# A change to a kernel

A Trainium2 kernel in Tile. Each change is traced through the code before it is run; then its result is given, and at the end why.

## The reference

~~~python
import numpy as np
def setup_inputs():
    return {
        "x": np.random.randn(8192, 8192).astype(np.float32),
        "k": 1,
    }
def reference(x: np.ndarray, k: int) -> np.ndarray:
    return np.rot90(x, k)
import numpy as _np_drawn
_drawn = setup_inputs
def setup_inputs():
    _np_drawn.random.seed(146725708)
    return _drawn()
~~~

## The kernel

This version passes the check below.

~~~python
import copy
import concourse.bass as bass
import concourse.tile as tile
from concourse import mybir
P = 128
R = 1024
T = R // P
W = 4096
G = 4
J = W // (G * P)
CH = G * P
F = G * R
SLOTS = T * J - 1
Q = 32
BY_DVE = 3
BY_POOL = 7
LAST_DVE = 6
LAST_POOL = 6
LAST_PE = [0, 1, 3, 5, 7]
BY_PE = [0, 4]
EARLY = range(T + 2)
BOTH = EARLY[-4:]
END = T
H = 2
LAND = 2
OUTS = 3
LINE = 1024
START = [1, 0, 2, 1, 0, 2, 1, 0]
TURN = [[1, 2, 0, 1, 0, 2, 1, 0], [2, 1, 0, 2, 0, 1, 2, 0]]
TIGHT = 4
HEAD = 224
def whole_reads(nc):
    for fn in nc.m.functions:
        for block in fn.blocks:
            for n, ins in enumerate(block.instructions):
                if not isinstance(ins, mybir.InstDMACopy):
                    continue
                src = ins.ins[0]
                ap = [list(d) for d in src.ap]
                if len(ap) == 3 and ap[2][0] == 1 and ap[1][0] == ap[2][1]:
                    ap = [ap[0], [1, 1], [1, ap[1][1] * ap[2][1]]]
                    block.instructions[n] = copy.replace(
                        ins,
                        ins=[copy.replace(src, ap=ap)],
                        ant_dge_precooked=False,
                    )
class Rows:
    def __init__(self, x, top, few, cols):
        self.x, self.top, self.few, self.cols = x, top, few, cols
    def at(self, shift):
        if isinstance(shift, int):
            return self.x[self.top + shift : self.top + shift + P, self.cols][self.few, :]
        return self.x[bass.ds(self.top + shift, P), self.cols]
    def key(self):
        return (str(self.few), str(self.cols))
def key_of(v):
    if isinstance(v, bass.AP):
        return (v.tensor.name, v.offset, str(list(v.ap)))
    if isinstance(v, Rows):
        return v.key()
    return str(v)
class Op:
    def __init__(self, name, args, kwargs):
        self.name, self.args, self.kwargs, self.inc = name, args, kwargs, None
    def then_inc(self, sem, n=1):
        assert self.inc is None
        self.inc = (sem, n)
    def key(self):
        if self.name == "wait_ge":
            return (self.name, str(self.args[0]))
        named = sorted((k, key_of(v)) for k, v in self.kwargs.items())
        return (self.name, [key_of(v) for v in self.args], named, str(self.inc))
    def run(self, e, shift=0, value=None):
        if self.name == "wait_ge":
            e.wait_ge(self.args[0], self.args[1] if value is None else value)
            return
        kwargs = {k: v.at(shift) if isinstance(v, Rows) else v for k, v in self.kwargs.items()}
        i = getattr(e, self.name)(*self.args, **kwargs)
        if self.inc:
            i.then_inc(*self.inc)
class Program:
    def __init__(self):
        self.parts, self.now = {}, None
    def part(self, kk):
        self.now = self.parts.setdefault(kk, [])
    def __getattr__(self, name):
        def record(*args, **kwargs):
            op = Op(name, args, kwargs)
            self.now.append(op)
            return op
        return record
    def play(self, nc, e, first=None, times=0):
        span = range(first, first + 2 * times) if times else range(0)
        for kk, ops in self.parts.items():
            if kk not in span:
                for op in ops:
                    op.run(e)
            elif kk == first:
                self.loop(nc, e, first, times)
    def loop(self, nc, e, first, times):
        turns = [
            [op for kk in (first + 2 * i, first + 2 * i + 1) for op in self.parts[kk]]
            for i in range(times)
        ]
        for i, ops in enumerate(turns):
            assert len(ops) == len(turns[0]), (str(e.engine), i, len(ops), len(turns[0]))
            for a, b in zip(ops, turns[0]):
                assert a.key() == b.key(), (str(e.engine), i, a.key(), b.key())
        with nc.Fori(1, times + 1, engines=[e.engine]) as i:
            passed = nc.alloc_semaphore("passed") if e is nc.gpsimd else None
            waited = False
            for ops in zip(*turns):
                op = ops[0]
                if waited and op.name != "wait_ge" and passed is not None:
                    e.sem_inc(passed, 1)
                waited = op.name == "wait_ge"
                if op.name == "wait_ge":
                    n = [o.args[1] for o in ops]
                    step = n[1] - n[0]
                    assert n == [n[0] + k * step for k in range(times)]
                    assert n[0] > 0 and step >= 0
                    op.run(e, value=i * step + (n[0] - step) if step else n[0])
                    continue
                left = [v.top for o in ops for v in o.kwargs.values() if isinstance(v, Rows)]
                if left:
                    step = left[1] - left[0]
                    assert left == [left[0] + k * step for k in range(times)]
                    op.run(e, shift=i * step - step)
                else:
                    op.run(e)
def slot(kk, t, j):
    return t * J + j if kk % 2 == 0 else j * J + t
def kernel_body(tc: tile.TileContext, x: bass.AP, k: bass.AP, out: bass.AP):
    nc = tc.nc
    assert k == 1, f"only k=1 supported, got {k}"
    nc.at_finalize(whole_reads)
    N, M = x.shape
    dt = x.dtype
    macros = [(r0, c0) for r0 in range(0, N, R) for c0 in range(0, M, W)]
    KK = len(macros)
    n_out = KK * J
    n_load = KK * T
    assert T == J
    outs = [(kk, range(T), [j]) for kk in range(KK - 1) for j in range(J)]
    wide = T // END
    for t in range(0, T, END):
        outs.append((KK - 1, range(t, t + END), range(wide)))
    outs += [(KK - 1, range(T), [j]) for j in range(wide, J)]
    assert len(outs) == n_out
    outs = [(*o, [(j, g * P) for j in reversed(o[2]) for g in range(G)]) for o in outs]
    def by_pe(kk):
        if kk == 0:
            return list(range(J))
        if kk == KK - 1:
            return LAST_PE
        return BY_PE if kk < KK - 2 else [*range(0, J, 2), J - 1]
    def mixed(kk, j):
        return j == 0 and 0 < kk < KK - 1
    def whole(kk, t):
        return [j for j in by_pe(kk) if t == T - 1 or not mixed(kk, j)]
    def in_quadrants(kk, t, j):
        return j not in whole(kk, t)
    both = [mixed(kk, js[0]) for kk, _, js, _ in outs]
    moved = [in_quadrants(kk, 0, js[0]) for kk, _, js, _ in outs]
    FIRST = [n_out - J, n_out - J + 1]
    parts, evicted, seen = {}, {}, 0
    for n, (kk, ts, js, blocks) in enumerate(outs):
        if moved[n] and not both[n]:
            continue
        rows = len(ts) * P
        end = len(blocks) * rows
        ends = [F // H, F - CH, F] if kk < KK - 1 else [F // H, end]
        if kk < KK - 1 and js[0] == J - 1:
            ends = [F // H, F // H + rows, F]
        spans = [range(lo, hi, P) for lo, hi in zip([0, *ends], ends)]
        halves = [(i + (kk == KK - 1)) % H for i in range(len(spans))]
        order = [seen + i for i in range(len(spans))]
        if n in FIRST:
            tiles = [range(T // 2), range(T // 2, T)]
            if n == FIRST[0]:
                tiles = [range(T // 2), range(T // 2, T - 1), [T - 1]]
            spans = [[g * rows + t * P for g in range(G) for t in few] for few in tiles]
            halves = [1, 0, 0][: len(spans)]
            order = [seen, seen + 1, seen + 3] if n == FIRST[0] else [seen - 1, seen + 1]
        elif both[n]:
            spans = [[g * rows + (T - 1) * P for g in range(G)]]
        elif kk < KK - 1 and js[0] == 0:
            tiles = [range(T // 2), range(T // 2, T - 1), [T - 1]]
            spans = [[g * rows + t * P for g in range(G) for t in few] for few in tiles]
        parts[n] = []
        for span, h, k in zip(spans, halves, order):
            cols = [
                f
                for f in span
                if kk == KK - 1 or js[0] < J - 1 or ts[f % rows // P] < T - 1
            ]
            parts[n].append((k, h, tuple(cols)))
            evicted[k] = seen
            seen += 1
    def moved_until(n):
        return sum(moved[: n + 1])
    def turned_until(n):
        return sum(len(parts[i]) for i in range(n + 1) if i in parts)
    head = nc.alloc_sbuf_tensor("head", [P, HEAD], dt)
    ident, scratch = head[:, :P], head[:, P : P + 1]
    bufs = [nc.alloc_sbuf_tensor(f"buf{i}", [P, F], dt) for i in range(LAND + OUTS)]
    ring = nc.alloc_sbuf_tensor("ring", [P, SLOTS * CH], dt)
    for b in bufs:
        assert nc.lookup_mloc(b).addr % LINE == 0
    ps = [
        nc.alloc_psum_tensor(f"ps{h}", [P, F // H], mybir.dt.float32)
        for h in range(H)
    ]
    corner = ps[1][:, F // H - CH :]
    s_id = nc.alloc_semaphore("s_id")
    s_land = [nc.alloc_semaphore(f"s_land{i}") for i in range(LAND + OUTS)]
    s_store = [nc.alloc_semaphore(f"s_store{i}") for i in range(LAND + OUTS)]
    s_rev = nc.alloc_semaphore("s_rev")
    s_half = nc.alloc_semaphore("s_half")
    s_ev = nc.alloc_semaphore("s_ev")
    s_corner = nc.alloc_semaphore("s_corner")
    s_freed = nc.alloc_semaphore("s_freed")
    s_act = nc.alloc_semaphore("s_act")
    s_dve = nc.alloc_semaphore("s_dve")
    s_pool = nc.alloc_semaphore("s_pool")
    def load_buf(m):
        if m < T:
            return m % (LAND + OUTS)
        return LAND + 2 if m == T else (m - T - 1) % LAND
    def out_buf(n):
        e = n - (KK * J - J)
        if e < 0:
            return LAND + (START if n < J else TURN[n // J % 2])[n % J]
        ends = [load_buf(n_load - 2)]
        ends += [LAND + OUTS - 1, load_buf(n_load - 1)]
        ends += [LAND + i for i in reversed(range(OUTS - 1))]
        return ends[e % len(ends)]
    def once(e):
        seen = {}
        def wait(sem, n):
            if seen.get(sem, 0) < n:
                seen[sem] = n
                e.wait_ge(sem, n)
        return wait
    def room_for(wait, n):
        b = out_buf(n)
        stores = [i for i in range(n) if out_buf(i) == b]
        loads = [i for i in range(n_load) if load_buf(i) == b]
        if stores:
            wait(s_store[b], 16 * len(stores))
        elif loads:
            taken(wait, loads[-1])
    def tight(n):
        return J <= n < n_out - J and n % J == TIGHT
    def taken(wait, m):
        kk, t = divmod(m, T)
        wait(s_rev, max(rev[m, j] for j in range(J)))
        if t == T - 1 and kk < KK - 1:
            wait(s_corner, kk + 1)
    def strides(js, unit):
        for n in range(len(js), 0, -1):
            if len(js) % n:
                continue
            step = js[1] - js[0] if n > 1 else 1
            jump = js[n] - js[0] if n < len(js) else 0
            if js == [js[0] + i * jump + k * step for i in range(len(js) // n) for k in range(n)]:
                return [[jump * unit, len(js) // n]] * (n < len(js)) + [[step * unit, n]]
    def split(js):
        while js:
            n = max(n for n in range(1, len(js) + 1) if strides(js[:n], 1))
            yield js[:n]
            js = js[n:]
    pieces, rev = {}, {}
    done = 0
    for m in range(n_load):
        kk, t = divmod(m, T)
        here = whole(kk, t)
        rest = [j for j in range(J) if j not in here]
        if kk == KK - 1:
            got = [here, rest] if t < T - 1 else [here[:1], here[1:-1], rest, here[-1:]]
        elif t < T - 1:
            got = [here, rest]
        else:
            inner = [j for j in here if 0 < j < J - 1]
            got = [here[:1], [j for j in rest if j < J - 1], [J - 1], inner]
        got = [part for js in got for part in split(js)]
        pieces[m] = got
        for js in got:
            done += 1
            for j in js:
                rev[m, j] = done
    def at(v, first, dims):
        return bass.AP(
            tensor=v.tensor, offset=v[:, first : first + 1].offset, ap=[v.ap[0], *dims]
        )
    def landed(b, js):
        return at(bufs[b][:], (js[0] + 1) * CH - 1, [*strides(js, CH), [-1, CH]])
    def chunk(kk, t, js):
        if (kk, t, js[0]) == (KK - 1, T - 1, J - 1):
            return at(ring[:], 0, [[CH, 1], [1, CH]])
        places = [slot(kk, t, j) for j in js]
        assert max(places) < SLOTS
        return at(ring[:], places[0] * CH, [*strides(places, CH), [1, CH]])
    def moves(n, share):
        kk, ts, (j,), _ = outs[n]
        rows = len(ts) * P
        ends = (0, J - 1) if both[n] else (J - 1,)
        places = [slot(kk, t, j) for t in ts if t < T - 1 or j not in ends]
        ((step, tiles),) = strides(places, CH)
        for a, q in share:
            yield (
                at(
                    bufs[out_buf(n)][q * Q : q * Q + Q, :],
                    a * Q,
                    [[rows, G], [P, tiles], [1, Q]],
                ),
                at(
                    ring[a * Q : a * Q + Q, :],
                    places[0] * CH + q * Q,
                    [[P, G], [step, tiles], [1, Q]],
                ),
            )
    pairs = [(a, q) for a in range(P // Q) for q in range(P // Q)]
    def shares(n):
        d, g = (BY_DVE, BY_POOL) if n < n_out - J else (LAST_DVE, LAST_POOL)
        return pairs[:d], pairs[d : d + g], pairs[d + g :]
    def load(e, m, queue):
        r0, c0 = macros[m // T]
        b = load_buf(m)
        rows = slice(0, P)
        if m in BOTH:
            rows = slice(0 if queue is nc.scalar else 1, P, 2)
        r = r0 + m % T * P
        e.dma_start(
            out=bufs[b][rows, :], in_=Rows(x, r, rows, slice(c0, c0 + W))
        ).then_inc(s_land[b], 16)
    def queues(m):
        if m in BOTH:
            return [nc.scalar, nc.sync]
        return [nc.sync if m in EARLY and m % 2 else nc.scalar]
    def load_in_turn(e, m, queue):
        if queue not in queues(m):
            return
        last = [i for i in range(m) if load_buf(i) == load_buf(m)]
        taken(e.wait_ge, last[-1])
        load(e, m, queue)
    def landings(m):
        return 16 * sum(1 + (i in BOTH) for i in range(m + 1) if load_buf(i) == load_buf(m))
    def turned_in(n):
        kk, _, (j,), _ = outs[n]
        return rev[kk * T + T - 1 - (j == J - 1 or both[n]), j]
    with tc.tile_critical():
        for m in range(LAND + OUTS):
            for e in queues(m):
                program = Program()
                program.part(-1)
                load(program, m, e)
                program.play(nc, e)
    tc.close()
    tc.compile()
    def by_gpsimd(e):
        e.part(-1)
        e.memset(ident, 0.0).then_inc(s_id, 1)
        e.wait_ge(s_id, 1)
        e.affine_select(
            out=ident,
            in_=ident,
            compare_op=mybir.AluOpType.not_equal,
            fill=1.0,
            base=0,
            pattern=[[-1, P]],
            channel_multiplier=1,
        ).then_inc(s_id, 1)
        wait = once(e)
        for n, (kk, _, js, _) in enumerate(outs):
            e.part(kk)
            if moved[n]:
                room_for(wait, n)
                wait(s_rev, turned_in(n))
                share = shares(n)[1]
                for c, (to, of) in enumerate(moves(n, share)):
                    if c == len(share) - 1:
                        wait(s_act, moved_until(n))
                        wait(s_dve, moved_until(n))
                    i = e.tensor_copy(out=to, in_=of)
                i.then_inc(s_pool, 1)
    def by_sync(e):
        e.part(-1)
        wait = once(e)
        for m in EARLY[LAND + OUTS :]:
            load_in_turn(e, m, nc.sync)
        for n, (kk, ts, js, blocks) in enumerate(outs):
            r0, c0 = macros[kk]
            rows = len(ts) * P
            b = out_buf(n)
            if moved[n]:
                wait(s_pool, moved_until(n))
            if n in parts:
                wait(s_ev, turned_until(n))
            groups = len(blocks)
            top = M - c0 - js[0] * CH - groups * P
            left = r0 + ts[0] * P
            e.dma_start(
                out=out[top : top + groups * P, left : left + rows].rearrange(
                    "(g m) f -> m g f", m=P
                ),
                in_=bufs[b][:, : groups * rows].rearrange("m (g f) -> m g f", f=rows),
            ).then_inc(s_store[b], 16)
    def by_vector(e):
        wait = once(e)
        for m in range(n_load):
            kk, t = divmod(m, T)
            e.part(kk)
            b = load_buf(m)
            n = m - T
            if n >= 0 and moved[n]:
                room_for(wait, n)
                wait(s_rev, turned_in(n))
                for to, of in moves(n, shares(n)[0]):
                    i = e.tensor_copy(out=to, in_=of)
                i.then_inc(s_dve, 1)
            e.wait_ge(s_land[b], landings(m))
            if n >= 0:
                if moved[n]:
                    e.wait_ge(s_pool, moved_until(n))
                if n in parts:
                    e.wait_ge(s_half, turned_until(n))
            for js in pieces[m]:
                if (m, js[0]) == (n_load - 1, J - 1):
                    e.wait_ge(s_half, turned_until(KK * J - J))
                if kk < KK - 1 and (t, js[0]) == (T - 1, J - 1):
                    wait(s_rev, rev[m, 0])
                    e.tensor_copy(
                        out=at(bufs[b][:], 0, [[CH, 1], [1, CH]]), in_=landed(b, js)
                    ).then_inc(s_rev, 1)
                    continue
                turn = e.transpose if in_quadrants(kk, t, js[0]) else e.tensor_copy
                turn(out=chunk(kk, t, js), in_=landed(b, js)).then_inc(s_rev, 1)
        for n in range(n_out - J, n_out):
            if moved[n]:
                room_for(wait, n)
                wait(s_rev, turned_in(n))
                for to, of in moves(n, shares(n)[0]):
                    i = e.tensor_copy(out=to, in_=of)
                i.then_inc(s_dve, 1)
    def in_turn():
        for n in parts:
            if n == FIRST[0]:
                early, late = parts[n], parts[FIRST[1]]
                yield n, early[:2]
                yield FIRST[1], late[:1]
                yield n, early[2:]
                yield FIRST[1], late[1:]
            elif n != FIRST[1]:
                yield n, parts[n]
    def by_tensor(e):
        e.part(-1)
        wait = once(e)
        e.wait_ge(s_id, 2)
        used = {}
        for n, some in in_turn():
            kk, ts, js, blocks = outs[n]
            e.part(kk)
            rows = len(ts) * P
            order = [(part, f) for part in some for f in part[2]]
            if js[0] == 0 and kk < KK - 1:
                late = parts[n][-1]
                order.sort(key=lambda o: (o[0] == late, o[1] % rows, o[1]))
            last = dict(order)
            for part, f in order:
                _, h, cols = part
                j, off = blocks[f // rows]
                t = ts[f % rows // P]
                if kk < KK - 1 and js[0] == 0 and f == parts[n][-1][2][0]:
                    m = kk * T + T - 1
                    wait(s_rev, rev[m, J - 1])
                    wait(s_freed, kk)
                    for g in range(G):
                        i = e.transpose(
                            corner[:, g * P : g * P + P],
                            bufs[load_buf(m)][:, g * P : g * P + P],
                            ident,
                        )
                    i.then_inc(s_corner, 1)
                if n == KK * J - J and h:
                    wait(s_freed, KK - 1)
                if used.get(h, part) != part:
                    wait(s_ev, evicted[used[h][0]] + 1)
                wait(s_rev, rev[kk * T + t, j])
                if part == parts[n][0] and f == last[part] and n != FIRST[1] and not tight(n) and not both[n]:
                    room_for(wait, n)
                to = cols.index(f) * P
                i = e.transpose(
                    ps[h][:, to : to + P],
                    chunk(kk, t, [j])[:, 0, off : off + P],
                    ident,
                )
                if f == last[part]:
                    i.then_inc(s_half, 1)
                    used[h] = part
    def load_behind(n):
        kk, _, js, _ = outs[n]
        if both[n]:
            return len(shares(n)[2])
        if not moved[n]:
            return len(parts[n]) - 1 if js[0] == 0 and kk else 0
        return 3 if js[0] > 1 and n - 1 in parts else None
    def by_scalar(e):
        e.part(-1)
        wait = once(e)
        e.wait_ge(s_id, 2)
        e.copy(scratch, ident[:, :1])
        for m in EARLY[LAND + OUTS :]:
            load_in_turn(e, m, nc.scalar)
        for n, (kk, ts, js, blocks) in enumerate(outs):
            e.part(kk)
            rows = len(ts) * P
            b = out_buf(n)
            copies = list(moves(n, shares(n)[2])) if moved[n] else []
            steps = copies + parts.get(n, [])
            due = load_behind(n)
            due = len(steps) if due is None else due
            for i, step in enumerate(steps):
                if i == due:
                    load_behind_output(e, n)
                if i == 0:
                    if moved[n] or tight(n) or n == FIRST[1] or (kk < KK - 1 and js[0] == J - 1):
                        room_for(wait, n)
                if kk < KK - 1 and js[0] == J - 1 and i == (1 if copies else 0):
                    e.wait_ge(s_corner, kk + 1)
                    e.copy(
                        at(bufs[b][:], rows - P, [[rows, G], [1, P]]),
                        at(corner, 0, [[P, G], [1, P]]),
                    ).then_inc(s_freed, 1)
                if i < len(copies):
                    to, of = step
                    op = e.copy(to, of)
                    if i == len(copies) - 1:
                        op.then_inc(s_act, 1)
                    continue
                k, h, cols = step
                e.wait_ge(s_half, k + 1)
                run, deep = len(cols) * P, 1
                if cols[-1] - cols[0] >= run:
                    run = P * sum(f // rows == cols[0] // rows for f in cols)
                    deep = len(cols) * P // run
                e.copy(
                    at(bufs[b][:], cols[0], [[rows, deep], [1, run]]),
                    at(ps[h][:], 0, [[run, deep], [1, run]]),
                ).then_inc(s_ev, 1)
            if due == len(steps):
                load_behind_output(e, n)
    def load_behind_output(e, n):
        m = n + T + 1
        if m not in EARLY and m < n_load:
            load_in_turn(e, m, nc.scalar)
    for e, by, first, times in (
        (nc.sync, by_sync, None, 0),
        (nc.gpsimd, by_gpsimd, 1, 6),
        (nc.vector, by_vector, 2, 6),
        (nc.tensor, by_tensor, 2, 6),
        (nc.scalar, by_scalar, 1, 6),
    ):
        program = Program()
        by(program)
        program.play(nc, e, first, times)
    last = {out_buf(n): n for n in range(n_out)}
    for b in sorted(last, key=last.get):
        nc.sync.wait_ge(s_store[b], 16 * sum(out_buf(n) == b for n in range(n_out)))
_INS = ['x', 'k']
_OUTS = [((8192, 8192), 'float32')]
_NUMBERS = {'k': 1}
def kernel(**inputs):
    import numpy as _np
    import concourse.bacc as _bacc
    import concourse.tile as _tile
    from concourse import mybir as _mybir
    from concourse.bass_utils import run_bass_kernel_spmd as _run
    nc = _bacc.Bacc("TRN2", target_bir_lowering=False, num_devices=1)
    arrays, args = {}, []
    for name in _INS:
        if name in _NUMBERS:
            args.append(_NUMBERS[name])
            continue
        a = _np.ascontiguousarray(inputs[name])
        if a.dtype.kind in "iu":
            a = a.astype(_np.int64)
        arrays[f"in_{name}_dram"] = a
        args.append(nc.dram_tensor(f"in_{name}_dram", a.shape, _mybir.dt.from_np(a.dtype), kind="ExternalInput").ap())
    for i, (shape, dtype) in enumerate(_OUTS):
        dt = _mybir.dt.from_np(_np.dtype(dtype))
        args.append(nc.dram_tensor(f"out_{i}_dram", shape, dt, kind="ExternalOutput").ap())
    with _tile.TileContext(nc) as tc:
        kernel_body(tc, *args)
    r = _run(nc, [arrays], core_ids=[0])
    got = tuple(r.results[0][f"out_{i}_dram"] for i in range(len(_OUTS)))
    return got[0]
~~~

## The check

Each version is built for the chip and then run in the instruction-level simulator with its race detector on. The run must end, and the outputs must be finite and agree with the reference within bounds. A version can fail by a data race, a semaphore race, a deadlock, NaN or inf, wrong values, a read of memory that it has not written, or a refusal by the build. The simulator fills memory that was never written with NaN and refuses most reads of bytes that still belong to an earlier tile. Tile gives a tile its slot at its first write; tiles of one tag take their slots in the order in which the code first writes them, while other ready work may be reordered; a deadlock over slots is found when the kernel is built. The race detector takes semaphore waits and drains, with what follows from them, as order. Queue order serves between TensorE's matmuls and transposes, except in the row-tile case below; on another engine it does not order a compute instruction's write after an earlier compute instruction's read, whatever the distance. It also counts as data races, when nothing orders them, two engines on one PSUM bank and 32-partition quadrant, reads included; two matmuls from different row tiles of one tiling mode into one bank and quadrant; and two Pool instructions in which different Q7 cores both read or both write the same 16 partitions, the cores being counted from each operand's start partition. A wait on an engine's compute instruction covers its earlier compute instructions. Most reads of SBUF or PSUM bytes last written under another tensor's name are refused, padding included.

## Change 1, to the kernel above

~~~diff
--- before.py
+++ after.py
@@ -28,6 +28,7 @@
 START = [1, 0, 2, 1, 0, 2, 1, 0]
 TURN = [[1, 2, 0, 1, 0, 2, 1, 0], [2, 1, 0, 2, 0, 1, 2, 0]]
 TIGHT = 4
+FILLS = 3
 HEAD = 224
 def whole_reads(nc):
     for fn in nc.m.functions:
@@ -156,12 +157,19 @@
         return BY_PE if kk < KK - 2 else [*range(0, J, 2), J - 1]
     def mixed(kk, j):
         return j == 0 and 0 < kk < KK - 1
+    def staged(kk, j):
+        return j == TIGHT and 0 < kk < KK - 2
     def whole(kk, t):
-        return [j for j in by_pe(kk) if t == T - 1 or not mixed(kk, j)]
+        return [
+            j for j in by_pe(kk) if t == T - 1 or not (mixed(kk, j) or staged(kk, j))
+        ]
     def in_quadrants(kk, t, j):
         return j not in whole(kk, t)
     both = [mixed(kk, js[0]) for kk, _, js, _ in outs]
-    moved = [in_quadrants(kk, 0, js[0]) for kk, _, js, _ in outs]
+    stage = [staged(kk, js[0]) for kk, _, js, _ in outs]
+    moved = [
+        in_quadrants(kk, 0, js[0]) and not staged(kk, js[0]) for kk, _, js, _ in outs
+    ]
     FIRST = [n_out - J, n_out - J + 1]
     parts, evicted, seen = {}, {}, 0
     for n, (kk, ts, js, blocks) in enumerate(outs):
@@ -182,7 +190,7 @@
             spans = [[g * rows + t * P for g in range(G) for t in few] for few in tiles]
             halves = [1, 0, 0][: len(spans)]
             order = [seen, seen + 1, seen + 3] if n == FIRST[0] else [seen - 1, seen + 1]
-        elif both[n]:
+        elif both[n] or stage[n]:
             spans = [[g * rows + (T - 1) * P for g in range(G)]]
         elif kk < KK - 1 and js[0] == 0:
             tiles = [range(T // 2), range(T // 2, T - 1), [T - 1]]
@@ -207,10 +215,8 @@
     ring = nc.alloc_sbuf_tensor("ring", [P, SLOTS * CH], dt)
     for b in bufs:
         assert nc.lookup_mloc(b).addr % LINE == 0
-    ps = [
-        nc.alloc_psum_tensor(f"ps{h}", [P, F // H], mybir.dt.float32)
-        for h in range(H)
-    ]
+    psum = nc.alloc_psum_tensor("psum", [P, F], mybir.dt.float32)
+    ps = [psum[:, h * F // H : (h + 1) * F // H] for h in range(H)]
     corner = ps[1][:, F // H - CH :]
     s_id = nc.alloc_semaphore("s_id")
     s_land = [nc.alloc_semaphore(f"s_land{i}") for i in range(LAND + OUTS)]
@@ -218,6 +224,8 @@
     s_rev = nc.alloc_semaphore("s_rev")
     s_half = nc.alloc_semaphore("s_half")
     s_ev = nc.alloc_semaphore("s_ev")
+    s_fill = nc.alloc_semaphore("s_fill")
+    s_stage = nc.alloc_semaphore("s_stage")
     s_corner = nc.alloc_semaphore("s_corner")
     s_freed = nc.alloc_semaphore("s_freed")
     s_act = nc.alloc_semaphore("s_act")
@@ -314,6 +322,22 @@
                     a * Q,
                     [[rows, G], [P, tiles], [1, Q]],
                 ),
+                at(
+                    ring[a * Q : a * Q + Q, :],
+                    places[0] * CH + q * Q,
+                    [[P, G], [step, tiles], [1, Q]],
+                ),
+            )
+    UP = (T - 1) * P
+    def staged_until(n):
+        return sum(stage[: n + 1])
+    def fills(n):
+        kk, _, (j,), _ = outs[n]
+        places = [slot(kk, t, j) for t in range(T - 1)]
+        ((step, tiles),) = strides(places, CH)
+        for a, q in pairs:
+            yield (
+                at(psum[q * Q : q * Q + Q, :], a * Q, [[UP, G], [P, tiles], [1, Q]]),
                 at(
                     ring[a * Q : a * Q + Q, :],
                     places[0] * CH + q * Q,
@@ -423,6 +447,8 @@
             if n >= 0:
                 if moved[n]:
                     e.wait_ge(s_pool, moved_until(n))
+                if stage[n]:
+                    e.wait_ge(s_fill, staged_until(n))
                 if n in parts:
                     e.wait_ge(s_half, turned_until(n))
             for js in pieces[m]:
@@ -484,7 +510,9 @@
                     i.then_inc(s_corner, 1)
                 if n == KK * J - J and h:
                     wait(s_freed, KK - 1)
-                if used.get(h, part) != part:
+                if stage[n]:
+                    wait(s_stage, staged_until(n))
+                elif used.get(h, part) != part:
                     wait(s_ev, evicted[used[h][0]] + 1)
                 wait(s_rev, rev[kk * T + t, j])
                 if part == parts[n][0] and f == last[part] and n != FIRST[1] and not tight(n) and not both[n]:
@@ -498,6 +526,8 @@
                 if f == last[part]:
                     i.then_inc(s_half, 1)
                     used[h] = part
+                    if stage[n]:
+                        used[1] = part
     def load_behind(n):
         kk, _, js, _ = outs[n]
         if both[n]:
@@ -520,12 +550,17 @@
             steps = copies + parts.get(n, [])
             due = load_behind(n)
             due = len(steps) if due is None else due
+            if stage[n]:
+                fill(e, wait, n, range(3 * FILLS, len(pairs)))
             for i, step in enumerate(steps):
                 if i == due:
                     load_behind_output(e, n)
                 if i == 0:
                     if moved[n] or tight(n) or n == FIRST[1] or (kk < KK - 1 and js[0] == J - 1):
                         room_for(wait, n)
+                    if stage[n]:
+                        e.wait_ge(s_fill, staged_until(n))
+                        evict_stage(e, b, rows)
                 if kk < KK - 1 and js[0] == J - 1 and i == (1 if copies else 0):
                     e.wait_ge(s_corner, kk + 1)
                     e.copy(
@@ -546,10 +581,29 @@
                     deep = len(cols) * P // run
                 e.copy(
                     at(bufs[b][:], cols[0], [[rows, deep], [1, run]]),
-                    at(ps[h][:], 0, [[run, deep], [1, run]]),
+                    at(ps[h], 0, [[run, deep], [1, run]]),
                 ).then_inc(s_ev, 1)
             if due == len(steps):
                 load_behind_output(e, n)
+            for i in range(1, 4):
+                if n + i < n_out and stage[n + i]:
+                    fill(e, wait, n + i, range((3 - i) * FILLS, (4 - i) * FILLS))
+    def fill(e, wait, n, some):
+        wait(s_rev, rev[outs[n][0] * T + T - 2, TIGHT])
+        wait(s_ev, turned_until(n - 1))
+        every = list(fills(n))
+        for i in some:
+            op = e.copy(*every[i])
+            if i == len(every) - 1:
+                op.then_inc(s_fill, 1)
+    def evict_stage(e, b, rows):
+        for g in range(0, G, 2):
+            op = e.copy(
+                at(bufs[b][:], g * rows, [[rows, 2], [1, UP]]),
+                at(psum[:], g * UP, [[UP, 2], [1, UP]]),
+            )
+            if g == 0:
+                op.then_inc(s_stage, 1)
     def load_behind_output(e, n):
         m = n + T + 1
         if m not in EARLY and m < n_load:
~~~

### Trace

1. The diff, in order.
- `FILLS = 3`: a count of copies per batch.
- `staged(kk, j)`: j == 4 for kk 1..13. `whole` now drops it for t < 7. `stage` is new, and `moved` excludes it.
- Staged outputs get one span, tile t = 7 only.
- `ps0`/`ps1` become views of one `psum` [128, 4096] fp32.
- New semaphores are `s_fill` and `s_stage`.
- `fills(n)`: 16 copies from ring into PSUM.
- Vector waits on `s_fill` before reusing ring slots.
- Tensor waits on `s_stage` in place of `s_ev` and sets `used[1]`.
- Scalar: fills, `evict_stage`, and `at(ps[h], ...)`.

2. Constants. KK = 16, T = J = 8, CH = 512, F = 4096. `psum` is 16 KiB per partition, exactly the 8 banks the two old tensors took. `psum[:, h * F // H : (h + 1) * F // H]` gives columns 0..2047 (banks 0-3) and 2048..4095 (banks 4-7). `corner` is columns 3584..4095, bank 7. Slicing an AP again is already done on `chunk(...)[:, 0, off:...]`, so the form is legal.

3. Does the fill stay off bank 7? UP = 896. The last element is 3*896 + 6*128 + 96 + 31 = 3583, so banks 0-6 only. The corner for macro kk is written by TensorE at j = 0 and read by ScalarE at j = 7, so it sits in bank 7 throughout the stage, untouched.

4. Do the fill values match what the eviction expects? `moves` for a mixed output takes ring[a*32.., place + q*32] to bufs[q*32.., a*32] with dims [rows, G], [P, tiles], [1, 32]; `fills` is the same map with UP for rows. `evict_stage` reads g*896 for two g and writes g*1024, 896 columns each. TensorE supplies columns g*1024 + 896 from t = 7. All 1024 columns of each g are covered once.

5. Who writes those ring chunks? For kk 1..13 and t < 7, `here` is empty and `rest` is 0..7; `split([])` yields nothing and `split` of 0..7 yields one piece, one [CH, 8] dim. `in_quadrants(kk, t, 0)` is true, so VectorE transposes 32x32 blocks for all eight, j = 4 included. The largest place, for odd kk with t = 6, is 7*8 + 6 = 62, below 63. At t = 7 `whole` is [0, 4], so `inner` = [4] is still a reversed copy, which TensorE turns. Both forms fit their readers.

6. Can a fill read early? It waits `rev[kk*8+6, 4]`; VectorE's increment there covers its earlier pieces t = 0..5. Could that wait hang? At j = 1 ScalarE has just run `load_behind_output`, whose `taken` asks for load kk*8 + 8, later than kk*8 + 6, so nothing new is demanded.

7. Can the ring be overwritten too soon? For odd kk, places 32..38 are read. Load (kk+1, t = 4) writes 32..39. There n = m - 8 is the staged output, and VectorE waits `s_fill` at `staged_until(n)` and `s_half` for the t = 7 chunk in place 39. For even kk the places 4, 12, ..., 60 are likewise rewritten by load (kk+1, 4). `s_fill` is on the sixteenth copy and covers earlier ones.

8. Batches: at j = 1, range(0, 3); j = 2, range(3, 6); j = 3, range(6, 9); at j = 4, range(9, 16). All 16 run once.

9. PSUM before the fill. `wait(s_ev, turned_until(n - 1))`: for kk = 1 that is 24 + 1 = 25 (8 outputs of 3 parts, then the mixed j = 0). It covers every earlier eviction, including the previous macro's unsignalled second `evict_stage` read, because a later `s_ev` increment on ScalarE covers it. TensorE's writes precede those evictions through `s_half`. After j = 0 TensorE's next PSUM write is the staged part, which waits `s_stage`. No bank has two engines here.

10. Does the early `s_stage` let TensorE in too soon? It fires on the g = 0, 1 read, columns 0..1791, banks 0-3. TensorE then writes h = 0, columns 0..511, bank 0. The second read is 1792..3583, banks 3-6. Disjoint. The next write to ps[0] or ps[1] waits for this part's `s_ev`, as `used[0]` and `used[1]` both name it. The next corner write, bank 7, waits `s_freed`.

11. ScalarE reading its own fills: `e.wait_ge(s_fill, staged_until(n))` precedes `evict_stage`. Room in the output buffer: `tight(n)` holds for kk 1..13 at j = 4, so `room_for` comes first. SyncE waits the stage part's `s_ev`, which follows both evictions on ScalarE.

12. Deadlock at j = 4? `due` is 0, so ScalarE waits for load n + 7 = (kk+1, 3). VectorE at that load needs only j = 3 from Pool, ScalarE and itself, already issued. At j = 5 it needs (kk+1, 4), which needs `s_fill`, already issued, and TensorE's staged part, released by `s_stage` and `rev[kk*8+7, 4]`. No cycle.

13. Loop folding. ScalarE folds kk 1..12, VectorE and TensorE 2..13, Pool 1..12. Stage macros run 1..13, so ScalarE's turns all contain stages; VectorE sees stages 1..12 with `s_fill` 1, 3, 5, ... and 2, 4, ...; TensorE's `s_stage` starts at 2 and 3, step 2. `s_ev` steps by 4 a turn. The `rev` count per macro is equal for 1..13, and ScalarE's `taken` reaches at most load (13, 6). `once` drops the same repeats in each turn, so lengths and keys agree. kk = 14 lies outside every loop.

14. Operand rules. ScalarE may write PSUM in fp32; the fill has a partition dim plus three, as `moves` has. The Trainium skill's PSUM page permits 4-byte writes by this engine and limits one bank only for a matmul output; SBUF quadrants differing from output quadrants were already used by ScalarE's copies in `moves`.

15. Weighing: the riskiest access is TensorE's bank 0 write beside ScalarE's second `evict_stage` read; 512 columns against a start of 1792 closes it, with `used[1]` holding the other half. A pass is expected, the remaining doubt being a builder refusal of the wide PSUM write.

Verdict before the run: it passes the check (chance of passing: 84 in 100).

### Result

The version passed the check. It also gave the right result on a Trainium2 chip.

## Why change 1 passed

A near version failed with a data race:

~~~text
RaceCondition: Single-core race (core 0)
WRITE(psum) without proper synchronization with prior op READ(psum) which is Activation instruction #48, but this WRITE is only synchronized with Activation instructions through #46.
Prior Instruction I-2017 : ACT TensorCopy wait:S[s_half]>=R[Activation_tmp_2014] out=[dt.float32@buf4_set+896:[[4096, 128], [1024, 4], [1, 128]]] in=[dt.float32@psum_set:[[4096, 128], [1, 512]]]  update:S[s_ev]++1
Current Instruction I-2040 : ACT TensorCopy wait:S[s_rev]>=R[Activation_tmp_2037] out=[dt.float32@psum_set:[[4096, 32], [128, 28], [1, 32]]] in=[dt.float32@ring_set+16384:[[32256, 32], [128, 4], [512, 7], [1, 32]]] 
~~~

From that version to this one:

~~~diff
--- before.py
+++ after.py
@@ -560,4 +560,5 @@
                         room_for(wait, n)
                     if stage[n]:
+                        e.wait_ge(s_fill, staged_until(n))
                         evict_stage(e, b, rows)
                 if kk < KK - 1 and js[0] == J - 1 and i == (1 if copies else 0):
@@ -590,4 +591,5 @@
     def fill(e, wait, n, some):
         wait(s_rev, rev[outs[n][0] * T + T - 2, TIGHT])
+        wait(s_ev, turned_until(n - 1))
         every = list(fills(n))
         for i in some:
~~~

The easiest place to break is the first batch of fills. At j = 1 of a stage macro, ScalarE runs `fill`, whose copies write `psum` from column 0. The mixed output at j = 0 has just been evicted from that bank by ScalarE's own `e.copy(` out of `ps[h]`. The write therefore follows a read on one engine. By the check's stated rule, queue order on an engine other than TensorE does not order a write after an earlier read, whatever the distance.

In this version `wait(s_ev, turned_until(n - 1))` supplies the order. For kk = 1 the value is 24 + 1 = 25, the count after the mixed eviction.

The near version lacked that line, and its message names the pair. The prior read, I-2017, goes to `buf4_set+896` and increments `s_ev`. 896 is 7 × 128, the t = 7 tile. `TURN[1][0]` = 2 gives buffer LAND + 2 = 4, so this is j = 0 of an odd macro. The current write, I-2040, reads `ring_set+16384`, which is 32 × 512: place 32, j = 4, t = 0, the first fill. I-2040 waited only on `s_rev`, and ScalarE's order was known only through #46, short of #48.

The same wait covers the previous macro's second `evict_stage` read, since a wait on an engine's compute instruction covers its earlier compute instructions.

The trace in hindsight. The forecast was right. Step 9 decided it: it names `wait(s_ev, turned_until(n - 1))` and its value 25, which recounts correctly, and extends it to the earlier `evict_stage` read.

Step 12 is false in "needs only j = 3 from Pool, ScalarE and itself": VectorE at load (kk+1, 3) also waits on `s_land` and, through `room_for`, on `s_store`. ScalarE issues that load earlier, at j = 2, so the conclusion of no cycle stands.

The other numbers recount: last fill column 3583, banks 0-3 and 3-6 for the two reads, `taken` up to load (13, 6). The result settles step 15's doubt: the build accepts the wide PSUM write. The chip run gave the right result too.

To carry over. When a change makes ScalarE write PSUM that ScalarE itself has just read out, look for a semaphore wait covering that read, or an explicit drain, before the first write, because the check does not take queue order on that engine as order.
